# A change to a kernel

A Trainium2 kernel in raw Bass. Each change is traced through the code before it is run; then its result is given, and at the end why.

## The inputs

From the reference program:

~~~python
D_MODEL = 1024
BATCH = 1
SEQ = 256
DEPTH = 2
DEC_BATCH = 8
DEC_SEQ = 1
PAST_LEN = 2048
PAGE_SIZE = 128
D_CONV = D_MODEL // 2
CONV_W = 3
RET_HEADS = 4
RET_DK = 128
RET_DV = 128
D_RET = RET_HEADS * RET_DK
RET_CHUNK = 128
ROPE_BASE = 10000.0
D_FF = 3584
N_EXPERTS = 8
TOP_K = 2
D_EXPERT = 3584
D_PLE = 256
EPS = 1e-6
N_IN = 3 * D_CONV + 4 * D_RET + 2 * D_MODEL
N_DENSE = (DEPTH + 1) // 2
N_MOE = DEPTH // 2
kernel_name = "hybrid_conv_retention_moe_decoder_step"
_drawn_inputs = setup_inputs
def setup_inputs(seed: int = 0) -> dict:
    key = jax.random.key(seed)
    ks = jax.random.split(key, 32)
    f32 = jnp.float32
    nrm = lambda k, shape, scale: jax.random.normal(k, shape, f32) * scale
    gain = lambda k, shape: 1.0 + 0.02 * jax.random.normal(k, shape, f32)
    return {
        "x_prompt": nrm(ks[0], (BATCH, SEQ, D_MODEL), 1.0),
        "x_sample": nrm(ks[1], (DEC_BATCH, DEC_SEQ, D_MODEL), 1.0),
        "state_conv": nrm(ks[2], (DEPTH, DEC_BATCH, CONV_W - 1, D_CONV), 1.0),
        "state_ret": nrm(ks[3], (DEPTH, DEC_BATCH, RET_HEADS, RET_DK, RET_DV), 0.1),
        "p_prompt": nrm(ks[4], (DEPTH, BATCH, SEQ, D_PLE), 1.0),
        "p_sample": nrm(ks[5], (DEPTH, DEC_BATCH, DEC_SEQ, D_PLE), 1.0),
        "norm_mix_g": gain(ks[6], (DEPTH, D_MODEL)),
        "w_in": nrm(ks[7], (DEPTH, D_MODEL, N_IN), D_MODEL ** -0.5),
        "conv_w": nrm(ks[8], (DEPTH, CONV_W, D_CONV), CONV_W ** -0.5),
        "w_conv_out": nrm(ks[9], (DEPTH, D_CONV, D_MODEL), D_CONV ** -0.5),
        "w_ret_out": nrm(ks[10], (DEPTH, RET_HEADS * RET_DV, D_MODEL), (RET_HEADS * RET_DV) ** -0.5),
        "w_o": nrm(ks[11], (DEPTH, D_MODEL, D_MODEL), D_MODEL ** -0.5),
        "norm_ffn_g": gain(ks[12], (DEPTH, D_MODEL)),
        "w_dense_gu": nrm(ks[13], (N_DENSE, D_MODEL, 2 * D_FF), D_MODEL ** -0.5),
        "w_dense_down": nrm(ks[14], (N_DENSE, D_FF, D_MODEL), D_FF ** -0.5),
        "w_router": nrm(ks[15], (N_MOE, D_MODEL, N_EXPERTS), D_MODEL ** -0.5),
        "w_exp_gu": nrm(ks[16], (N_MOE, N_EXPERTS, D_MODEL, 2 * D_EXPERT), D_MODEL ** -0.5),
        "w_exp_down": nrm(ks[17], (N_MOE, N_EXPERTS, D_EXPERT, D_MODEL), D_EXPERT ** -0.5),
        "norm_ple_g": gain(ks[18], (DEPTH, D_MODEL)),
        "w_ple": nrm(ks[19], (DEPTH, D_PLE, D_MODEL), D_PLE ** -0.5),
        "w_ple_gate": nrm(ks[20], (DEPTH, D_MODEL, D_MODEL), D_MODEL ** -0.5),
        "norm_final_g": gain(ks[21], (D_MODEL,)),
    }
def setup_inputs(seed=0):
    import zlib
    import numpy as np
    out = dict(_drawn_inputs(seed))
    spreads = {}
    factors = {'norm_ple_g': 5.186, 'norm_final_g': 2.73}
    for name, (base, spread) in spreads.items():
        noise = np.random.default_rng([zlib.crc32(name.encode()), seed]).standard_normal(out[name].shape)
        drawn = base * np.exp(spread * noise) if base else spread * noise
        out[name] = __import__('jax').numpy.asarray(drawn.astype(out[name].dtype))
    for name, factor in factors.items():
        out[name] = (out[name] * factor).astype(out[name].dtype)
    return out
~~~

## The kernel

This version passes the check below. Parts that the changes do not touch are left out, as marked.

~~~python
import numpy as np
import concourse.bass as bass
from concourse import mybir
from contextlib import ExitStack
D = 1024
SEQ = 256
NB = 8
T = SEQ + NB
KT = D // 128
DC = 512
NH = 4
DK = 128
DR = NH * DK
# ... lines 14 to 20 left out
CH = 2048
RAW, CAST = 6, 3
AHEAD = 2
RING = 3
C_ID, C_ONE, C_CENT = 0, 128, 256
# ... lines 26 to 33 stand in the diff
def constants():
    c = np.zeros((128, NCONST), np.float32)
    c[:, C_ID:C_ID + 128] = np.eye(128)
    c[:, C_ONE:C_ONE + 128] = 1.0
    c[:, C_CENT:C_CENT + 128] = np.eye(128) - 1.0 / DK
    half = DK // 2
    inv = (10000.0 ** (-np.arange(half) / half)).astype(np.float32)
    pos = np.concatenate([np.arange(SEQ), np.full(NB, PAST)]).astype(np.float32)
    ang = (pos[None, :] * inv[:, None]).astype(np.float32).astype(np.float64)
    c[:half, C_COS:C_COS + T] = np.cos(ang)
    c[half:, C_COS:C_COS + T] = np.cos(ang)
    c[:half, C_SIN:C_SIN + T] = np.sin(ang)
    c[half:, C_SIN:C_SIN + T] = -np.sin(ang)
    m = np.arange(128)[:, None]
    l = np.arange(SEQ)[None, :]
    s = DK ** -0.5
    for h in range(NH):
        lg = float(np.log(np.float32(GAMMA[h])))
        d = np.where(l >= m, np.exp(np.maximum(l - m, 0) * lg), 0.0) * s
# ... lines 53 to 59 stand in the diff
    return c
def chunk_bases():
    b, at = [], 0
    for l in range(DEPTH):
        s = {}
# ... lines 65 to 91 left out
GAIN = {0: 0, 3: 8, 1: 16, 4: 24, 2: 32, 5: 40, 6: 48}
CONVW = 56
def program(nc, A, O):
# ... lines 95 to 98 left out
    with es:
        def sb(name, shape, dt=F32):
            return es.enter_context(nc.sbuf_tensor(name, shape, dt))
        def sem(name):
            return es.enter_context(nc.semaphore(name))
        raw = sb("raw", [128, RAW, CH])
        whi = sb("whi", [128, CAST, CH], F32R)
        wlo = sb("wlo", [128, CAST, CH], F32R)
        x = sb("x", [128, KT, T])
        xh = sb("xh", [128, KT * T], F32R)
        xl = sb("xl", [128, KT * T], F32R)
        z = sb("z", [128, 28 * T])
        con = sb("con", [128, NCONST])
        idr = sb("idr", [128, 128], F32R)
        vec = sb("vec", [128, 80])
        cst = sb("cst", [128, DEPTH, 4, 16])
        ph = sb("ph", [128, 4, T], F32R)
        pl = sb("pl", [128, 4, T], F32R)
        ub = sb("ub", [128, 4, 2 + SEQ])
        us = sb("us", [128, 4, NB])
        cbt = sb("cbt", [128, 4, 18])
        rstd = sb("rstd", [128, T])
        sq = sb("sq", [128, T])
        sacc = sb("sacc", [128, T])
        FR = 28 * T
        fr_at = nc.sbuf_usable_end - FR * 4
        fr_at -= fr_at % 32
        fr = nc.alloc_sbuf_tensor_at("fr", [128, FR], F32R, offset=fr_at)
        scr = nc.alloc_sbuf_tensor_at("scr", [128, 20 * T], F32, offset=fr_at + 8 * T * 4)
        PS = es.enter_context(nc.psum_tensor("PS", [128, 8, 512], F32))
        ident = con[:, C_ID:C_ID + 128]
        ones = con[:, C_ONE:C_ONE + 128]
        centre = con[:, C_CENT:C_CENT + 128]
        cos = con[:, C_COS:C_COS + T]
# ... lines 133 to 139 stand in the diff
        zt = z[:, :].rearrange("p (t c) -> p t c", c=T)
        frt = fr[:, :].rearrange("p (t c) -> p t c", c=T)
        xht = xh[:, :].rearrange("p (t c) -> p t c", c=T)
        xlt = xl[:, :].rearrange("p (t c) -> p t c", c=T)
        xtok = z[0:TT, 0:3 * D].rearrange("p (t f) -> p t f", t=3)
        ptok = scr[0:TT, 0:3 * 512].rearrange("p (t f) -> p t f", t=3)
        vrow = z[0:56, 4608:4736]
        wrow = z[0:24, 5760:5888]
        crow = z[0:16, 4736:4736 + 1024].rearrange("p (l f) -> p l f", l=DEPTH)
        CBt, CCt, CHt = zt[:, 0:4, :], zt[:, 4:8, :], zt[:, 8:12, :]
        Qt, Kt, Vt, Gt = zt[:, 12:16, :], zt[:, 16:20, :], zt[:, 20:24, :], zt[:, 24:28, :]
# ... lines 151 to 158 stand in the diff
        diag = scr[0:TT, 1056:2112].rearrange("p (n c) -> p n c", c=TT)
        gdiag = scr[:, 0:1024].rearrange("p (k c) -> p k c", k=KT)
        frs = sb("frs", [TT, 3, 3])
        FIN_BANK = ((3, 4), (5, 6), (7, 0))
        gstat = scr[0:TT, 5184:5208].rearrange("p (a n) -> p a n", a=2)
        htok_h = fr[0:TT, 0:3072].rearrange("p (t f) -> p t f", t=3)
        htok_l = fr[0:TT, 3072:6144].rearrange("p (t f) -> p t f", t=3)
        actT_h, actT_l = fr[:, 6144:6656], fr[:, 6656:7168]
        gx = z[:, 3072:3072 + D]
        gh, gl = xh[:, 0:D], xl[:, 0:D]
        yh, yl = xh[:, D:2 * D], xl[:, D:2 * D]
        sel = ph[0:TT, 0:2, :].rearrange("p a t -> p (a t)")[:, 0:384].rearrange("p (i s) -> p i s", i=3)
        selT = pl[:, 0, :]
# ... lines 172 to 179 stand in the diff
        srs = sb("srs", [128, 1])
        passes = sb("passes", [1, 2], I32)
        idx = sb("idx", [TT, 3, 8], U32)
        raw_landed = [sem(f"raw_landed{i}") for i in range(RAW)]
# ... lines 184 to 187 left out
        tile_ready, tile_taken = sem("tile_ready"), sem("tile_taken")
# ... lines 189 to 198 left out
        rope_ready, bank3_ready, vT_ready, ktok_ready, vtok_ready = (
            sem("rope_ready"), sem("bank3_ready"), sem("vT_ready"), sem("ktok_ready"), sem("vtok_ready"))
# ... lines 201 to 205 left out
        o_ready, o_taken, os_taken, cent_ready, oc_ready, osq_ready, og_ready = (
            sem("o_ready"), sem("o_taken"), sem("os_taken"), sem("cent_ready"), sem("oc_ready"),
            sem("osq_ready"), sem("og_ready"))
# ... lines 209 to 231 left out
                                                       sem("lgT_done"), sem("count_ready"))
        sq_root = sb("sq_root", [128, T])
        nwt = sb("nwt", [128, T])
        epsb = sb("epsb", [128, 1])
# ... lines 236 to 241 stand in the diff
            if norm in (3, 6):
                return x_ready, 8 * (norm // 3 - 1) + j + 1
            base = {0: 1, 1: TB[0]["o"], 2: TB[0]["down1"], 4: TB[1]["o"]}[norm]
            return tile_taken, base + j + 1
# ... lines 246 to 287 left out
        def _(sp):
# ... lines 289 to 294 left out
            sp.dma_start(con[:, 0:256], A["constants"][:, 0:256]).then_inc(in_id, 16)
# ... lines 296 to 298 left out
            sp.dma_start(xtok[0:SEQ - 2 * TT, 2, :], xp[2 * TT:SEQ, :]).then_inc(in_x, 16)
            sp.dma_start(xtok[SEQ - 2 * TT:TT, 2, :], xs).then_inc(in_x, 16)
            def rows(w, nk):
                return w.rearrange("(k p) n -> p k n", p=128)[:, 0:nk, :]
            for l in range(DEPTH):
                b = CB[l]
                win = rows(A["w_in"][l], 8)
                if l == 0:
                    for i in range(14):
                        load(b["in"] + i, win[:, :, 256 * i:256 * i + 256])
                        if i == 1:
                            sp.dma_start(con[:, 256:], A["constants"][:, 256:]).then_inc(in_con, 16)
# ... lines 311 to 357 left out
            for i in range(3):
                for hf, half in enumerate((out_left, out_right)):
# ... lines 360 to 363 left out
                    else:
                        sp.dma_start(O["y_prompt"][0, 2 * TT:SEQ, cols], xtok[0:80, 2, cols]).then_inc(out_sent, 16)
# ... lines 366 to 368 left out
        def _(pool):
# ... lines 370 to 374 left out
            def squares(norm):
                tiles = {0: 5, 5: 5, 6: 6}.get(norm, KT)
                for j in range(tiles):
# ... lines 378 to 382 left out
                    else:
                        link(pool.tensor_tensor(sq[:, :], x[:, j, :], x[:, j, :], ALU.mult))
                        ins = pool.tensor_tensor(sacc[:, :], sacc[:, :], sq[:, :], ALU.add)
# ... lines 386 to 394 left out
            pool.dma_start(ptok[0:80, 2, :].rearrange("p (l f) -> p l f", l=2), pp[2 * TT:SEQ]).then_inc(in_p, 16)
# ... lines 396 to 400 left out
            for l in range(DEPTH):
# ... lines 402 to 415 left out
                pool.wait_ge(tile_taken, t["in"] + 12)
# ... lines 417 to 419 left out
                pool.tensor_tensor(ub[:, :, 2:2 + SEQ], CCt[:, :, 0:SEQ], CHt[:, :, 0:SEQ], ALU.mult).then_inc(u_ready, 1)
                pool.tensor_tensor(us[:, :, :], CCt[:, :, SEQ:T], CHt[:, :, SEQ:T], ALU.mult).then_inc(u_ready, 1)
# ... lines 422 to 426 left out
                pool.tensor_copy(cbt[:, :, 0:2], ub[:, :, SEQ:SEQ + 2]).then_inc(pad_done, 1)
                pool.tensor_copy(new[:, :, :, 0], old[:, :, :, 1]).then_inc(pad_done, 1)
                pool.tensor_copy(new[:, :, :, 1], us[:, :, :]).then_inc(pad_done, 1)
                pool.wait_ge(pad_done, 1 + 3 * (l + 1))
# ... lines 431 to 436 stand in the diff
                for h in range(NH):
                    r = 4 * l + h
                    pool.wait_ge(s_new, 2 * r + 2)
                    pool.dma_start(O["ret_sample"][l, :, h, :, :].rearrange("b d e -> d b e"),
                                   St[r % 2].rearrange("p (b e) -> p b e", b=8)).then_inc(s_sent[r % 2], 16)
                    if h + 2 < NH:
# ... lines 443 to 450 left out
                for j in range(KT):
                    pool.wait_ge(tile_taken, t["ret"] + j + 1)
# ... lines 453 to 463 left out
        def dense_act(act, cast, root, split_x):
            b, t = CB[0], TB[0]
            def pair(q, c, tile, turns=0):
                gb = ffn_tiles(q)[0]
                cast(c + AHEAD, turns)
                act.wait_ge(tile_taken, tile + 2 + 12 * turns)
                nc.scalar.activation(gb, gb, ACT.Silu).then_inc(f_silu, 1)
                cast(c + 1 + AHEAD, turns)
            def hi(q, pos, turns=0):
                act.wait_ge(f_act, 1 + q + 3 * turns)
                dst = frt[:, ds(turns * 6 + 2 * pos, 2), :]
                nc.scalar.activation(dst, ffn_tiles(q)[2], ACT.Copy).then_inc(f_hi, 1)
            for hf in range(2):
                c0 = b["ffn"] + 22 * hf
                t0 = t[f"gu{hf}"]
                if hf == 0:
                    cast(c0 + AHEAD)
                    root(1)
                    act.wait_ge(tile_taken, t0 + 2)
# ... lines 483 to 486 left out
                with act.Fori(0, 2) as it:
                    for q in range(3):
                        pair(7 * hf + 1 + q, c0 + 2 + 2 * q, t0 + 4 + 4 * q, it)
                        hi(7 * hf + q, q, it)
                hi(7 * hf + 6, 6)
                for i in range(8):
                    cast(c0 + 14 + i + AHEAD)
                    if hf == 1 and i > 0:
                        split_x(2, (i - 1,))
            split_x(2, (7,))
        def ple_act(act, cast, root, split_x, l, turns=0):
# ... lines 498 to 500 left out
            def sigmoids(i):
                for j in (2 * i, 2 * i + 1):
                    act.wait_ge(tile_taken, t["pg"] + j + 1)
                    nc.scalar.activation(zt[:, 8 + j, :], zt[:, 8 + j, :], ACT.Sigmoid).then_inc(psig, 1)
            for i in range(4):
# ... lines 506 to 509 left out
                if last and i == 1:
                    for k in range(KT):
                        nc.scalar.activation(gdiag[:, k, :], ident, ACT.Copy,
                                             scale=vec[:, GAIN[6] + k:GAIN[6] + k + 1]).then_inc(gdiag_done, 1)
# ... lines 514 to 522 left out
        def moe_act(act, cast, root, split_x):
            b = CB[1]["ffn"]
            act.wait_ge(in_wr, 16)
            nc.scalar.activation(wrh[:, :], wrr[:, :], ACT.Copy).then_inc(wr_hi, 1)
            act.wait_ge(logit_ready, 1)
            nc.scalar.activation(rt[:, 0:3], PS[0:TT, 7, 24:27], ACT.Sqrt, bias=epsb[0:TT, :],
                                 scale=1.0 / D).then_inc(route_act, 1)
            def token(i):
                act.wait_ge(tok_ready, 2 * i + 1)
                nc.scalar.activation(htok_h[:, i // 2, 512 * (i % 2):512 * (i % 2) + 512],
                                     PS[0:TT, 3 + i % 2, :], ACT.Copy).then_inc(tokh_done, 1)
# ... lines 534 to 537 left out
            def gathered(it):
                act.wait_ge(gath_ready, it * 2 + 1)
                nc.scalar.activation(gx[:, 0:512], PS[:, 5, :], ACT.Copy).then_inc(gx_left, 1)
            def turned(it):
                for i in range(2):
                    act.wait_ge(gT_ready, it * 2 + i + 1)
                    nc.scalar.activation(gh[:, 512 * i:512 * i + 512], PS[:, 5 + i, :], ACT.Copy).then_inc(gh_done, 1)
            def gate(m):
                act.wait_ge(g_ready, m + 1)
                nc.scalar.activation(sgm, PS[:, 2, :], ACT.Silu, scale=srs[:, 0:1]).then_inc(sg_done, 1)
            def hi(m):
                act.wait_ge(aT_ready, m + 1)
                nc.scalar.activation(actT_h, PS[:, 4, :], ACT.Copy).then_inc(aTh_done, 1)
            def outputs(it):
                act.wait_ge(y_ready, it + 1)
                for i in range(2):
                    nc.scalar.activation(yh[:, 512 * i:512 * i + 512], PS[:, i, :], ACT.Copy,
                                         scale=sgate[:, 0:1]).then_inc(yh_done, 1)
# ... lines 556 to 608 left out
        def _(act):
            def cast(c, turns=0):
# ... lines 611 to 613 left out
                nc.scalar.activation(whi[:, c % CAST, :], raw[:, c % RAW, :], ACT.Copy).then_inc(hi_done, 1)
            def split_x(norm, tiles=range(KT)):
                for j in tiles:
                    act.wait_ge(*x_at(norm, j))
                    nc.scalar.activation(xht[:, j, :], x[:, j, :], ACT.Copy,
                                         scale=vec[:, GAIN[norm] + j:GAIN[norm] + j + 1]).then_inc(xh_ready, 1)
            def root(norm):
# ... lines 621 to 624 left out
                nc.scalar.activation(sq_root[:, :], PS[:, 3, 0:T], ACT.Sqrt, bias=epsb[:, :],
                                     scale=1.0 / D).then_inc(root_ready, 1)
# ... lines 627 to 633 left out
            nc.scalar.activation(idr[:, :], ident, ACT.Copy).then_inc(idr_done, 1)
            act.wait_ge(eps_done, 1)
            act.wait_ge(tile_taken, 1)
# ... lines 637 to 640 left out
            for l in range(DEPTH):
# ... lines 642 to 645 left out
                for i in range(1, 14):
                    cast(b["in"] + i + AHEAD)
                    if l == 0 and i == 2:
                        act.wait_ge(p_ready, 1)
                        nc.scalar.activation(ph[:, :, :], PS[:, 4:8, 0:T], ACT.Copy).then_inc(p_hi, 1)
                act.wait_ge(a32, l + 1)
                nc.scalar.activation(fr[:, 0:4 * T], CHt, ACT.Copy).then_inc(a_hi, 1)
# ... lines 653 to 656 left out
                nc.scalar.activation(cout, PS[0:18, 7, 0:512], ACT.Copy).then_inc(cout_ready, 1)
                def sigmoids(s):
                    for n in (2 * s - 4, 2 * s - 3):
                        act.wait_ge(tile_taken, t["gate"] + n + 1)
                        g = gate_tile(n)
                        nc.scalar.activation(g, g, ACT.Sigmoid).then_inc(gsig, 1)
                for s in range(SLOTS):
                    if s < NH:
                        h = s
                        act.wait_ge(bank3_ready, 6 * l + s + 1)
# ... lines 667 to 673 stand in the diff
                    if 1 <= s < NH + 1:
                        act.wait_ge(o_ready, 4 * l + s)
                        nc.scalar.activation(so[:, s - 1, :], PS[:, 5, 384:512], ACT.Copy).then_inc(so_ready, 1)
                        nc.scalar.activation(Qt[:, s - 1, 0:SEQ], PS[:, 5, 0:SEQ], ACT.Copy).then_inc(o_taken, 1)
                    if s == 6:
                        act.wait_ge(cent_ready, l + 1)
                        nc.scalar.activation(Qt, PS[:, 4:8, 0:T], ACT.Copy).then_inc(oc_ready, 1)
                    if s == 7:
                        act.wait_ge(var_ready, l + 1)
                        nc.scalar.activation(gstat[:, 0, :], PS[0:TT, 3, 0:12], ACT.Sqrt, bias=epsb[0:TT, :],
                                             scale=1.0 / DK).then_inc(groot_ready, 1)
# ... lines 685 to 689 left out
                    if s == 8:
                        act.wait_ge(r32, l + 1)
                        nc.scalar.activation(fr[:, 0:4 * T], Qt, ACT.Copy).then_inc(r_hi, 1)
# ... lines 693 to 697 left out
                def m_round(j):
                    act.wait_ge(m32, 8 * l + j + 1)
                    nc.scalar.activation(frt[:, 8 + j, :], zt[:, j, :], ACT.Copy).then_inc(m_hi, 1)
                def take_pw(j):
                    p = t["pw"] + j
                    act.wait_ge(tile_ready, p + 1)
                    nc.scalar.activation(zt[:, 20 + j, :], PS[:, p % RING, 0:T], ACT.Copy).then_inc(tile_taken, 1)
# ... lines 705 to 708 left out
                act.wait_ge(tile_taken, t["pw"])
# ... lines 710 to 726 left out
            nc.scalar.activation(frs[:, 0, :], PS[0:TT, 1, 0:3], ACT.Sqrt, bias=epsb[0:TT, :],
                                 scale=1.0 / D).then_inc(root_ready, 1)
            act.wait_ge(frs_ready, 1)
            for i in range(3):
                act.wait_ge(finT_ready, 1)
                nc.scalar.activation(xtok[:, i, 0:512], PS[0:TT, FIN_BANK[i][0], :], ACT.Copy,
                                     scale=frs[:, 1, i:i + 1]).then_inc(out_left, 1)
        def dense_dve(dve, v, cast, recip, take, split_x):
# ... lines 735 to 749 left out
            def product(q, p, turns=0):
                gb, ub_, ab = ffn_tiles(q)
                dve.wait_ge(f_silu, q + 1 + 3 * turns)
                dve.wait_ge(tile_taken, p + 4 + 12 * turns)
                v.tensor_tensor(ab, gb, ub_, ALU.mult).then_inc(f_act, 1)
            def rest(q, pos, turns=0):
# ... lines 756 to 758 left out
                v.tensor_tensor(frt[:, ds(turns * 6 + 14 + 2 * pos, 2), :], ab,
                                frt[:, ds(turns * 6 + 2 * pos, 2), :].bitcast(F32), ALU.subtract).then_inc(f_lo, 1)
            for hf in range(2):
# ... lines 762 to 768 left out
                for i in range(8):
# ... lines 770 to 774 left out
                    v.tensor_tensor(x[:, i, :], PS[:, p % RING, 0:T], x[:, i, :], ALU.add).then_inc(tile_taken, 1)
                    dve.wait_ge(tile_taken, p + 1)
# ... lines 777 to 801 left out
        def moe_dve(dve, v, cast, recip, take, split_x, link, n_chain, newton, more_squares):
            b = CB[1]["ffn"]
            dve.wait_ge(wr_hi, 1)
            v.tensor_tensor(wrl[:, :], wrr[:, :], wrh[:, :].bitcast(F32), ALU.subtract).then_inc(wr_lo, 1)
# ... lines 806 to 833 left out
            v.tensor_tensor(dif, top[:, :, 0:2], top[:, :, 0:1].to_broadcast([TT, 3, 2]),
                            ALU.subtract).then_inc(route_dve, 1)
# ... lines 836 to 876 left out
            v.tensor_scalar(passes[:, 1:2], cnt[:, 9:10], float(NE), -2.0, ALU.mult, ALU.add).then_inc(dve_chain, 1)
# ... lines 878 to 888 left out
            def turned(it):
                for i in range(2):
                    dve.wait_ge(gh_done, it * 2 + i + 1)
                    v.tensor_tensor(gl[:, 512 * i:512 * i + 512], PS[:, 5 + i, :],
                                    gh[:, 512 * i:512 * i + 512].bitcast(F32), ALU.subtract).then_inc(gl_done, 1)
            def outputs(it):
                for i in range(2):
                    dve.wait_ge(yh_done, it * 2 + i + 1)
                    v.scalar_tensor_tensor(yl[:, 512 * i:512 * i + 512], PS[:, i, :], sgate[:, 0:1],
                                           yh[:, 512 * i:512 * i + 512].bitcast(F32),
                                           ALU.mult, ALU.subtract).then_inc(yl_done, 1)
# ... lines 900 to 907 left out
            def lo(m):
                dve.wait_ge(aTh_done, m + 1)
                v.tensor_tensor(actT_l, PS[:, 4, :], actT_h.bitcast(F32), ALU.subtract).then_inc(aTl_done, 1)
# ... lines 911 to 988 left out
        def _(dve):
# ... lines 990 to 995 left out
            def cast(c, turns=0):
                dve.wait_ge(hi_done, RAW * turns + c + 1)
                v.tensor_tensor(wlo[:, c % CAST, :], raw[:, c % RAW, :],
                                whi[:, c % CAST, :].bitcast(F32), ALU.subtract).then_inc(lo_done, 1)
            def split_x(n8, norm, j):
                dve.wait_ge(xh_ready, n8 + j + 1)
                v.scalar_tensor_tensor(xlt[:, j, :], x[:, j, :], vec[:, GAIN[norm] + j:GAIN[norm] + j + 1],
                                       xht[:, j, :].bitcast(F32), ALU.mult, ALU.subtract).then_inc(xl_ready, 1)
# ... lines 1004 to 1027 left out
            def take(p, dst, in1, op=ALU.mult, turns12=0):
                dve.wait_ge(tile_ready, p + 1 + turns12)
                v.tensor_tensor(dst, PS[:, p % RING, 0:T], in1, op).then_inc(tile_taken, 1)
            v.memset(epsb[:, :], EPS).then_inc(eps_done, 1)
            dve.wait_ge(tile_ready, 1)
            v.tensor_copy(vec[:, 0:56], PS[:, 0, 0:56]).then_inc(tile_taken, 1)
            for j in range(KT):
                dve.wait_ge(tile_ready, 2 + j)
                v.tensor_copy(x[:, j, :], PS[:, (1 + j) % RING, 0:T]).then_inc(tile_taken, 1)
                dve.wait_ge(tile_taken, 2 + j)
# ... lines 1038 to 1044 left out
            v.tensor_copy(cst[:, :, :, :].rearrange("p l k c -> p (l k c)"), PS[:, 9 % RING, 0:128]).then_inc(tile_taken, 1)
            cast(1)
            dve.wait_ge(in_con, 16)
            for l in range(DEPTH):
                b, t = CB[l], TB[l]
                mixn = NORM_OF["in", l]
                def w_in(i):
# ... lines 1052 to 1056 left out
                    if l == 0 and i == 2:
                        dve.wait_ge(p_hi, 1)
                        v.tensor_tensor(pl[:, :, :], PS[:, 4:8, 0:T], ph[:, :, :].bitcast(F32), ALU.subtract).then_inc(p_lo, 1)
                def rope(X, half, n):
                    def tab(a, lo):
                        return a[lo:lo + 64, :].unsqueeze(1).to_broadcast([64, 4, T])
                    if half == 0:
                        v.tensor_tensor(rtmp[0:64], X[64:128], tab(sin, 64), ALU.mult).then_inc(dve_chain, 1)
                        n_chain[0] += 1
                        link(v.tensor_tensor(rtmp[64:128], X[0:64], tab(sin, 0), ALU.mult))
                    else:
                        link(v.tensor_tensor(X, X, cos.unsqueeze(1).to_broadcast([128, 4, T]), ALU.mult))
                        v.tensor_tensor(X, X, rtmp, ALU.add).then_inc(rope_ready, 1)
                        dve.wait_ge(rope_ready, n)
                old = cst[:, l, :, :].rearrange("p k (b w) -> p k b w", w=2)
                def conv(tap):
                    for j in range(4):
                        w = vec[:, CONVW + 12 * l + 4 * tap + j:CONVW + 12 * l + 4 * tap + j + 1]
                        yp, ys = CCt[:, j, 0:SEQ], CCt[:, j, SEQ:T]
                        if tap == 2:
                            v.tensor_scalar(yp, ub[:, j, 2:2 + SEQ], w, None, ALU.mult).then_inc(dve_chain, 1)
                            ins = v.tensor_scalar(ys, us[:, j, :], w, None, ALU.mult)
                        else:
                            v.scalar_tensor_tensor(yp, ub[:, j, tap:tap + SEQ], w, yp, ALU.mult, ALU.add).then_inc(dve_chain, 1)
# ... lines 1081 to 1084 left out
                for i in range(14):
# ... lines 1086 to 1094 left out
                    elif i in (11, 12):
                        rope(Kt, i - 11, 2 * l + 2)
                dve.wait_ge(a_hi, l + 1)
                v.tensor_tensor(fr[:, 4 * T:8 * T].rearrange("p (k t) -> p k t", k=4), CHt,
                                frt[:, 0:4, :].bitcast(F32), ALU.subtract).then_inc(a_lo, 1)
# ... lines 1100 to 1103 left out
                for s in range(SLOTS):
                    if 1 <= s < NH + 1:
                        r = 4 * l + s - 1
                        def state(hf):
                            dve.wait_ge(kv_outer, 2 * r + hf + 1)
                            S = St[r % 2][:, 512 * hf:512 * hf + 512]
                            v.scalar_tensor_tensor(S, S, float(np.float32(GAMMA[s - 1])), PS[:, 7, :],
                                                   ALU.mult, ALU.add).then_inc(s_new, 1)
                        dve.wait_ge(s_in[r % 2], 16 * (r // 2 + 1))
                        state(0)
# ... lines 1114 to 1121 stand in the diff
                    if 1 <= s < NH + 1:
                        state(1)
                    if s == 7:
                        dve.wait_ge(groot_ready, l + 1)
                        link(v.reciprocal(gstat[:, 1, :], gstat[:, 0, :]))
                        link(v.tensor_scalar(gstat[:, 0, :], PS[0:TT, 3, 0:12], 1.0 / DK, EPS, ALU.mult, ALU.add))
                        newton(gstat[:, 1, :], gstat[:, 0, :])
                        v.tensor_tensor(diag, ident[0:TT, 0:TT].unsqueeze(1).to_broadcast([TT, 12, TT]),
                                        gstat[:, 1, :].unsqueeze(2).to_broadcast([TT, 12, TT]), ALU.mult).then_inc(diag_ready, 1)
# ... lines 1131 to 1139 left out
                    if s == 9:
                        dve.wait_ge(r32, l + 1)
                        dve.wait_ge(r_hi, l + 1)
                        v.tensor_tensor(fr[:, 4 * T:8 * T].rearrange("p (k t) -> p k t", k=4), Qt,
                                        frt[:, 0:4, :].bitcast(F32), ALU.subtract).then_inc(r_lo, 1)
                    if s < 2:
                        for j in range(4 * s, 4 * s + 4):
                            p = t["conv"] + j
                            dve.wait_ge(tile_ready, p + 1)
                            v.tensor_copy(zt[:, j, :], PS[:, p % RING, 0:T]).then_inc(tile_taken, 1)
# ... lines 1150 to 1152 left out
                def m_rest(j):
                    dve.wait_ge(m_hi, 8 * l + j + 1)
                    v.tensor_tensor(frt[:, 16 + j, :], zt[:, j, :], frt[:, 8 + j, :].bitcast(F32),
                                    ALU.subtract).then_inc(m_lo, 1)
                dve.wait_ge(a_gated, 8 * (l + 1))
                for i in range(2):
                    for j in range(4 * i, 4 * i + 4):
# ... lines 1160 to 1165 left out
                        v.tensor_tensor(rg_, PS[:, p % RING, 0:T], rg_, ALU.mult).then_inc(tile_taken, 1)
# ... lines 1167 to 1171 left out
                dve.wait_ge(tile_taken, t["o"])
                fn = NORM_OF["ffn", l]
                for i in range(4):
# ... lines 1175 to 1177 left out
                    for j in (2 * i, 2 * i + 1):
                        p = t["o"] + j
                        dve.wait_ge(tile_ready, p + 1)
                        v.tensor_tensor(x[:, j, :], PS[:, p % RING, 0:T], x[:, j, :], ALU.add).then_inc(tile_taken, 1)
                        dve.wait_ge(tile_taken, p + 1)
# ... lines 1183 to 1213 left out
        def moe_pe(pe, ready, three, chunk, stat):
            mm = nc.tensor.matmul
# ... lines 1216 to 1230 left out
            def places():
# ... lines 1232 to 1238 left out
                pe.wait_ge(tile_taken, TB[1]["o"] + 8)
# ... lines 1240 to 1302 left out
            def scatter(it, tiles, banks=(5, 6)):
                for j in tiles:
# ... lines 1305 to 1308 left out
                    mm(out, yl[:, 128 * j:128 * j + 128], selT, start=False, stop=True).then_inc(scat_ready, 1)
# ... lines 1310 to 1386 left out
        def _(pe):
            mm = nc.tensor.matmul
            def ready(c, turns=0):
                pe.wait_ge(lo_done, RAW * turns + c + 1)
            def free(p, turns12=0):
                if p >= RING:
                    pe.wait_ge(tile_taken, p - RING + 1 + turns12)
                return PS[:, p % RING, 0:T]
            def three(out, wh, wl, ah, al, first, last, begins=False):
# ... lines 1396 to 1399 left out
                return mm(out, wl, ah, start=False, stop=last)
# ... lines 1401 to 1414 left out
            def stat(norm):
# ... lines 1416 to 1419 left out
                if shared:
                    pe.wait_ge(sq2_ready, 1 + norm // 5)
                    mm(PS[:, 3, 0:T], ones, nwt[:, :], start=True, stop=False)
                mm(PS[:, 3, 0:T], ones, sacc[:, :], start=not shared, stop=True).then_inc(stat_ready, 1)
            pe.wait_ge(in_id, 16)
            pe.wait_ge(in_vec, 64)
            nc.tensor.transpose(PS[:, 0, 0:56], vrow, con[0:56, C_ID:C_ID + 56]).then_inc(tile_ready, 1)
            pe.wait_ge(in_x, 48)
            for j in range(KT):
                out = free(1 + j)
                for i in range(3):
                    ins = nc.tensor.transpose(out[:, TT * i:TT * i + TT], xtok[:, i, 128 * j:128 * j + 128],
                                              con[0:TT, C_ID:C_ID + TT])
# ... lines 1433 to 1435 left out
            nc.tensor.transpose(PS[:, 9 % RING, 128:152], wrow, con[0:24, C_ID:C_ID + 24])
            for l in range(DEPTH):
                for k in range(4):
                    ins = nc.tensor.transpose(PS[:, 9 % RING, (4 * l + k) * 16:(4 * l + k) * 16 + 16],
                                              crow[:, l, 128 * k:128 * k + 128], con[0:16, C_ID:C_ID + 16])
            ins.then_inc(tile_ready, 1)
            for l in range(DEPTH):
# ... lines 1443 to 1448 left out
                if l == 0:
                    pe.wait_ge(in_p, 64)
                    for j in range(4):
                        for i in range(3):
                            ins = nc.tensor.transpose(PS[:, 4 + j, TT * i:TT * i + TT], ptok[:, i, 128 * j:128 * j + 128],
                                                      con[0:TT, C_ID:C_ID + TT])
# ... lines 1455 to 1458 left out
                pe.wait_ge(ms_ready, turn_of(NORM_OF["in", l]) + 1)
                pe.wait_ge(cbt_ready, l + 1)
                pe.wait_ge(p_lo, 1)
                for k in range(4):
# ... lines 1463 to 1473 stand in the diff
                        if r > 0:
# ... lines 1475 to 1481 stand in the diff
                            mm(PS[:, 5, 384:512], ktok[:, 128 * i:128 * i + 128], vtok[:, 128 * i:128 * i + 128],
                               start=i == 0, stop=i == 1)
                        pe.wait_ge(sc_ready, 2 * r + 2)
                        mm(PS[:, 5, 0:256], vtok[:, 0:128], sc[:, 0:256], start=True, stop=False, skip_group_check=True)
                        mm(PS[:, 5, 128:256], vtok[:, 128:256], sc[:, 256:384], start=False, stop=True,
                           skip_group_check=True).then_inc(o_ready, 1)
                        pe.wait_ge(s_new, 2 * r + 1)
                        outer(1)
                    if s < NH + 2:
                        if s > 2:
                            pe.wait_ge(os_taken, 4 * l + s - 2)
# ... lines 1493 to 1499 stand in the diff
                            for i in range(NB):
                                ins = mm(PS[:, 3, 384 + i:385 + i], St[r % 2][:, 128 * i:128 * i + 128],
                                         Qt[:, s - 2, SEQ + i:SEQ + i + 1], start=True, stop=True)
                        ins.then_inc(bank3_ready, 1)
# ... lines 1504 to 1510 stand in the diff
                        pe.wait_ge(os_taken, 4 * l + 4)
                        pe.wait_ge(o_taken, 4 * l + 4)
                        for h in range(NH):
                            ins = mm(PS[:, 4 + h, 0:T], centre, Qt[:, h, :], start=True, stop=True)
                        ins.then_inc(cent_ready, 1)
                    if s == 7:
                        pe.wait_ge(osq_ready, l + 1)
                        for h in range(NH):
                            for i in range(3):
                                ins = mm(PS[0:TT, 3, 3 * h + i:3 * h + i + 1], rtmp[:, h, TT * i:TT * i + TT],
                                         ones[:, 0:1], start=True, stop=True)
                        ins.then_inc(var_ready, 1)
                    if s == 8:
                        pe.wait_ge(diag_ready, l + 1)
                        for h in range(NH):
                            ins = mm(PS[:, 4 + h, 0:T], ones[0:TT, :], diag[:, 3 * h:3 * h + 3, :], start=True, stop=True)
# ... lines 1527 to 1540 left out
                if l == 0:
                    for hf in range(2):
                        c0, t0 = b["ffn"] + 22 * hf, t[f"gu{hf}"]
                        if hf == 0:
# ... lines 1545 to 1551 left out
                        for i in range(8):
                            chunk(c0 + 14 + i, t[f"down{hf}"] + i, 14, 1, frt[:, 0:14, :], frt[:, 14:28, :],
                                  each=(f_lo, [7 * hf + k // 2 + 1 for k in range(14)]) if i == 0 else None)
# ... lines 1555 to 1559 left out
            pe.wait_ge(tile_taken, TB[1]["pg"] + 8)
            for k in range(KT):
                if k == 6:
                    pe.wait_ge(sq_ready, 7)
                    pe.wait_ge(sq2_ready, 4)
                    for i in range(3):
                        for n, part in enumerate((sacc, nwt, sq_root)):
                            ins = mm(PS[0:TT, 1, i:i + 1], part[:, TT * i:TT * i + TT], ones[:, 0:1],
# ... lines 1568 to 1570 left out
                for i in range(3):
                    ins = mm(PS[0:TT, FIN_BANK[i][k // 4], 128 * (k % 4):128 * (k % 4) + 128],
# ... lines 1573 to 1595 left out
~~~

## The check

Each version is built for the chip and then run in the instruction-level simulator with its race detector on. The run must end, and the outputs must be finite and agree with the reference within bounds. A version can fail by a data race, a semaphore race, a deadlock, NaN or inf, wrong values, a read of memory that it has not written, or a refusal by the build. The simulator fills memory that was never written with NaN and refuses most reads of bytes that still belong to an earlier tile.

## Change 1, to the kernel above

~~~diff
--- before.py
+++ after.py
@@ -26,8 +26,9 @@
 C_COS, C_SIN = 384, 384 + T
 C_DEC = C_SIN + T
 C_KD = C_DEC + NH * SEQ
-C_EYE8 = C_KD + NH * 2
-C_IOTA = C_EYE8 + 8
+C_EYE24 = C_KD + NH * 2
+C_M1, C_M2 = C_EYE24 + 8, C_EYE24 + 9
+C_IOTA = C_EYE24 + 10
 C_TRI = C_IOTA + 128
 NCONST = C_TRI + TT
 GAMMA = [1.0 - 2.0 ** (-5.0 - h) for h in range(NH)]
@@ -53,7 +54,9 @@
         c[:, C_DEC + h * SEQ:C_DEC + (h + 1) * SEQ] = d
         for i in range(2):
             c[:, C_KD + 2 * h + i] = np.exp((SEQ - 1 - 128 * i - m[:, 0]) * lg) * s
-    c[:8, C_EYE8:C_EYE8 + 8] = np.eye(8)
+    c[:24, C_EYE24:C_EYE24 + 8] = np.tile(np.eye(8), (3, 1))
+    c[8:16, C_M1] = 1.0
+    c[16:24, C_M2] = s
     c[:, C_IOTA:C_IOTA + 128] = np.arange(128)[None, :]
     t = np.arange(TT)
     c[:TT, C_TRI:C_TRI + TT] = (t[:, None] < t[None, :])
@@ -133,7 +136,8 @@
         sin = con[:, C_SIN:C_SIN + T]
         dec = con[:, C_DEC:C_DEC + NH * SEQ].rearrange("p (h l) -> p h l", h=NH)
         kd = con[:, C_KD:C_KD + 8]
-        eye8 = con[0:8, C_EYE8:C_EYE8 + 8]
+        eye24 = con[0:24, C_EYE24:C_EYE24 + 8]
+        m1, m2 = con[0:24, C_M1:C_M1 + 1], con[0:24, C_M2:C_M2 + 1]
         iota = con[0:TT, C_IOTA:C_IOTA + 128]
         iota8 = con[0:TT, C_IOTA:C_IOTA + 8]
         tri = con[0:TT, C_TRI:C_TRI + TT]
@@ -151,8 +155,8 @@
         rtmp = scr[:, 0:4 * T].rearrange("p (h t) -> p h t", h=4)
         ktok, vtok = scr[:, 0:256], scr[:, 256:512]
         sc = scr[:, 512:896]
-        vd = scr[0:8, 896:1920].rearrange("p (b e) -> p b e", b=8)
-        kss = scr[0:8, 1920:2048]
+        vd = fr[0:24, 8 * T + 896:8 * T + 1920].rearrange("p (b e) -> p b e", b=8)
+        kst = fr[0:24, 8 * T + 1920:8 * T + 2048]
         St = [scr[:, 2112 + 1024 * i:3136 + 1024 * i] for i in range(2)]
         so = scr[:, 4160:4672].rearrange("p (h e) -> p h e", h=4)
         cout = scr[0:18, 4672:5184]
@@ -172,8 +176,9 @@
         sgm, aam = z[:, 0:512], z[:, 512:1024]
         wrr = sb("wrr", [128, 64])
         rt = z[0:TT, 1600:2200]
-        wrh = sb("wrh", [128, 64], F32R)
-        wrl = sb("wrl", [128, 64], F32R)
+        wr2 = sb("wr2", [128, 128], F32R)
+        wrh, wrl = wr2[:, 0:64], wr2[:, 64:128]
+        vst = wr2[0:24, :]
         lgT = z[0:NE, 2400:2400 + T]
         posm = sb("posm", [TT, 3, ITEMS + 1])
         rg = sb("rg", [TT, 3, 2 + ITEMS])
@@ -236,6 +241,7 @@
         sgate = sb("sgate", [128, 1])
         eps_done, pprod = sem("eps_done"), sem("pprod")
         ms_ready = sem("ms_ready")
+        kst_ready, vst_ready, kv_rows = sem("kst_ready"), sem("vst_ready"), sem("kv_rows")
         def x_at(norm, j):
             if norm == 5:
                 return moe_done, 1
@@ -431,6 +437,11 @@
                 pool.nop().then_inc(cbt_ready, 1)
                 pool.wait_ge(y_conv, l + 1)
                 pool.tensor_tensor(CHt, CBt, CCt, ALU.mult).then_inc(a32, 1)
+                pool.wait_ge(rope_ready, 2 * l + 2)
+                pool.wait_ge(tile_taken, t["in"] + 24)
+                for n, X in enumerate((Kt, Vt)):
+                    pool.tensor_copy(sq[:, 96 * n:96 * n + 96].rearrange("p (h c b) -> p h c b", h=NH, c=3),
+                                     X[:, :, SEQ:T].unsqueeze(2).to_broadcast([128, NH, 3, NB])).then_inc(kv_rows, 1)
                 pool.wait_ge(cout_ready, l + 1)
                 pool.dma_start(O["conv_prompt"][l, 0, :, :], cout[0:2, :]).then_inc(cout_sent, 16)
                 pool.dma_start(O["conv_sample"][l].rearrange("b w c -> (b w) c"), cout[2:18, :]).then_inc(cout_sent, 16)
@@ -667,7 +678,7 @@
                         for i in range(2):
                             nc.scalar.activation(ktok[:, 128 * i:128 * i + 128], PS[:, 3, 128 * i:128 * i + 128], ACT.Copy,
                                                  scale=kd[:, 2 * h + i:2 * h + i + 1]).then_inc(ktok_ready, 1)
-                        nc.scalar.activation(kss, PS[0:8, 3, 256:384], ACT.Copy, scale=float(DK ** -0.5)).then_inc(ktok_ready, 1)
+                        nc.scalar.activation(kst, PS[0:24, 3, 256:384], ACT.Copy, scale=m1).then_inc(ktok_ready, 1)
                     if 2 <= s < NH + 2:
                         act.wait_ge(bank3_ready, 6 * l + s + 1)
                         nc.scalar.activation(Qt[:, s - 2, SEQ:T], PS[:, 3, 384:384 + NB], ACT.Copy).then_inc(os_taken, 1)
@@ -1114,8 +1125,15 @@
                     if s < NH:
                         dve.wait_ge(vT_ready, 4 * l + s + 1)
                         v.tensor_copy(vtok, PS[:, 6, 0:256]).then_inc(vtok_ready, 1)
-                        v.tensor_tensor(vd, PS[0:8, 6, 256:384].unsqueeze(1).to_broadcast([8, 8, 128]),
-                                        eye8.unsqueeze(2).to_broadcast([8, 8, 128]), ALU.mult).then_inc(vtok_ready, 1)
+                        v.tensor_scalar(vst, PS[0:24, 6, 256:384], m2, None, ALU.mult).then_inc(vst_ready, 1)
+                        dve.wait_ge(ktok_ready, 12 * l + 3 * s + 3)
+                        v.tensor_tensor(kst, PS[0:24, 3, 256:384], kst.bitcast(F32), ALU.subtract).then_inc(kst_ready, 1)
+                        dve.wait_ge(vst_ready, 8 * l + 2 * s + 1)
+                        v.scalar_tensor_tensor(vst, PS[0:24, 6, 256:384], float(DK ** -0.5), vst.bitcast(F32),
+                                               ALU.mult, ALU.subtract).then_inc(vst_ready, 1)
+                        dve.wait_ge(vst_ready, 8 * l + 2 * s + 2)
+                        v.tensor_tensor(vd, vst.bitcast(F32).unsqueeze(1).to_broadcast([24, 8, 128]),
+                                        eye24.unsqueeze(2).to_broadcast([24, 8, 128]), ALU.mult).then_inc(vtok_ready, 1)
                         dve.wait_ge(score_ready, 4 * l + s + 1)
                         v.tensor_tensor(sc[:, 0:256], PS[:, 4, 0:256], dec[:, s, :], ALU.mult).then_inc(sc_ready, 1)
                         v.tensor_tensor(sc[:, 256:384], PS[:, 4, 256:384], dec[:, s, 0:128], ALU.mult).then_inc(sc_ready, 1)
@@ -1463,11 +1481,13 @@
                     ins = nc.tensor.transpose(PS[0:18, 7, 128 * k:128 * k + 128], cbt[:, k, :], ident)
                 ins.then_inc(cbT_ready, 1)
                 pe.wait_ge(rope_ready, 2 * l + 2)
+                pe.wait_ge(kv_rows, 2 * l + 2)
                 pe.wait_ge(tile_taken, t["in"] + 24)
                 for s in range(SLOTS):
                     if s > 0 and s <= NH:
                         h, r = s - 1, 4 * l + s - 1
                         pe.wait_ge(ktok_ready, 3 * r + 3)
+                        pe.wait_ge(kst_ready, r + 1)
                         pe.wait_ge(vtok_ready, 2 * r + 2)
                         if h == 0:
                             pe.wait_ge(cout_ready, l + 1)
@@ -1475,7 +1495,7 @@
                             pe.wait_ge(s_new, 2 * r)
                             pe.wait_ge(o_taken, r)
                         def outer(hf):
-                            mm(PS[:, 7, :].rearrange("p (b e) -> p b e", b=4), kss, vd[:, 4 * hf:4 * hf + 4, :],
+                            mm(PS[:, 7, :].rearrange("p (b e) -> p b e", b=4), kst, vd[:, 4 * hf:4 * hf + 4, :],
                                start=True, stop=True).then_inc(kv_outer, 1)
                         outer(0)
                         for i in range(2):
@@ -1493,7 +1513,7 @@
                         if s < NH:
                             for i in range(2):
                                 nc.tensor.transpose(PS[:, 3, 128 * i:128 * i + 128], Kt[:, s, 128 * i:128 * i + 128], ident)
-                            ins = nc.tensor.transpose(PS[0:8, 3, 256:384], Kt[:, s, SEQ:T], ident)
+                            ins = nc.tensor.transpose(PS[0:24, 3, 256:384], sq[:, 24 * s:24 * s + 24], ident)
                         if s >= 2:
                             r = 4 * l + s - 2
                             pe.wait_ge(s_new, 2 * r + 2)
@@ -1504,7 +1524,7 @@
                     if s < NH:
                         for i in range(2):
                             nc.tensor.transpose(PS[:, 6, 128 * i:128 * i + 128], Vt[:, s, 128 * i:128 * i + 128], ident)
-                        nc.tensor.transpose(PS[0:8, 6, 256:384], Vt[:, s, SEQ:T], ident).then_inc(vT_ready, 1)
+                        nc.tensor.transpose(PS[0:24, 6, 256:384], sq[:, 96 + 24 * s:120 + 24 * s], ident).then_inc(vT_ready, 1)
                         mm(PS[:, 4, 0:256], Kt[:, s, 0:128], Qt[:, s, 0:256], start=True, stop=True)
                         mm(PS[:, 4, 256:384], Kt[:, s, 128:256], Qt[:, s, 128:256], start=True, stop=True).then_inc(score_ready, 1)
                     if s == 6:
~~~

### Trace

1. Hunks in order.
- Constants: `C_EYE24` (8 columns), `C_M1`, `C_M2`; `C_IOTA` and `NCONST` move up by 2.
- Table: identity tiled three times in rows 0-23, `C_M1` one in rows 8-15, `C_M2` = s in rows 16-23.
- Views `eye24`, `m1`, `m2`.
- `vd` and `kst` become F32R views of `fr`, 24 rows, at the former `scr` columns.
- `wr2` holds `wrh`, `wrl`, and `vst`.
- Semaphores `kst_ready`, `vst_ready`, `kv_rows`.
- Pool: two copies into `sq`, columns 0-191.
- ACT: `kst` from bank 3, scaled by `m1`.
- DVE: four instructions build `kst`, `vst`, `vd`, with a new read of bank 3.
- PE: waits on `kv_rows` and `kst_ready`, `outer` with `kst`, 24-row transposes from `sq` into banks 3 and 6.

2. Is the arithmetic right? The first `kst` is round(k*m1): rows 0-7 give 0, 8-15 give kh, 16-23 give 0. After `PS - kst` the rows hold kh, kl, kh. The first `vst` is round(v*m2): 0, 0, vh, with s applied. After `v*DK**-0.5 - vst` the rows hold vh, vh, vl. Contracting over 24 rows gives kh*vh + kl*vh + kh*vl. `eye24` row p has its one at column p mod 8, so `vd` keeps each sample's own block. The scale sits on v once, and `kst` carries none. Values hold to about the split's precision.

3. Layout of `sq`: `"p (h c b)"` with c=3, b=8 puts head h at 24h. PE reads `sq[:, 24*s:24*s+24]`; s=3 ends at 96. V is at 96+24s to 120+24s; s=3 ends at 192, below T=264. Each transpose yields 24 rows by 128, three copies of the eight samples. It matches.

4. Is `sq` filled from final data? Pool waits `rope_ready >= 2l+2`, the value of the K rope, and `tile_taken >= t["in"]+24`, the count PE itself uses before reading `Vt`. PE waits `kv_rows >= 2l+2`. Overwriting: Pool's later squares come after its `s_new >= 2r+2` loop. For r=4l+3 that needs `outer(1)` at s=4, behind every `sq` transpose on PE. Earlier Pool use of `sq` and `sacc` is for a norm, each of whose instructions Pool waits for before the next.

5. Bytes of `kst` and `vd`. `fr` at 8T+896 is the address of `scr` column 896, so only rows 8-23 are new. `vd` overlaps `rtmp` (0-1055), written by DVE before. `diag` and `ptok` overlap in rows below 88, and already shared rows 0-7; `diag` is written at s=7, after `outer(1)` of head 3. `kst` rewrite at s: ACT waits `bank3_ready >= 6l+s+1`, incremented by PE after `outer(1)` of the previous head. `vd` rewrite waits `vT_ready`, likewise later on PE. Layer 1 meets the FFN use of `fr`, whose matmuls precede the retention on PE. No new hole appears.

6. `vst` shares `wr2` with `wrh`. `wrh` is written only in `moe_act`, after `in_wr`, in layer 1 behind the mixer; the last `vst` read is at s=3. The order follows through PE and the later tiles.

7. Operand legality. `kst` and `vd` are both F32R, with 24 rows at partition 0, output 4x128=512 fp32 in bank 7. DVE instructions have one PSUM input each. `m1` and `m2` are [24,1]. Pool copies SBUF to SBUF only. Every F32R buffer is written as F32R by ACT or DVE. Fine.

8. Space. Printed tensors: raw, whi, wlo 98304; x, xh, xl 25344; z 29568; con 2170*4=8680; idr, vec, cst 1344; ph, pl 8448; ub, us, cbt 4544; rstd, sq, sacc 3168; wrr, wr2, frs 804; sq_root, nwt 2112; fr 29568: 211884. The usable size is about 212992, leaving 1108 for posm, rg, idx and small ones. ITEMS is left out, so the total cannot be closed; growth is 8 bytes in `con` (32 at most with padding), so a refusal is improbable.

9. Counts. `ktok_ready` gains 3 per head: l=0, s=0 waits 3; s=2 waits 9; l=1, s=3 waits 24, the total. `vst_ready` gains 2 per head: waits 1, 2 at s=0 and 15, 16 at l=1, s=3. `kst_ready` waits r+1. All are met by ordered increments.

10. Deadlock? DVE at s waits on ACT's third `ktok_ready`, which needs `bank3_ready` of s. At s=2 PE first waits `s_new >= 2r+2` with r=4l, given by DVE's `state(1)` in s=1. ACT's previous waits include `o_ready` of PE step s-1, fed by `sc_ready` of DVE step s-2. Each edge points back. No cycle. Pool's wait for ropes does not block DVE, since `a32` is posted earlier on Pool.

11. Bank 3 against PE. DVE now reads `PS[0:24, 3, 256:384]`. PE's next write to bank 3 is in step s+1, behind `pe.wait_ge(kst_ready, r + 1)`. At s=3, step 4 waits too, then writes columns 384-391. Closed.

12. Bank 3 against ACT. After the `kst` activation at s, what does ACT do next? For s=0 nothing; for s=1 it reads bank 5. For s=2 and s=3 it meets `act.wait_ge(bank3_ready, 6 * l + s + 1)`, already met, then `nc.scalar.activation(Qt[:, s - 2, SEQ:T], PS[:, 3, 384:384 + NB], ...)`. At l=0, s=2, the third increment brings `ktok_ready` to 9, and DVE is released by exactly that value to read `PS[0:24, 3, 256:384]`. ACT's read of bank 3, partitions 0-127, starts at the same moment. Does anything order them? ACT has no wait on `kst_ready`; DVE has no wait on `os_taken`. PE waits on both only later. Nothing orders the pair.

13. Does it count, being two reads at disjoint columns? The Trainium skill's PSUM page says any two different engines on one bank and quadrant collide, ScalarE read with VectorE read included, whatever the columns, with wrong data returned. Both touch quadrant 0 of bank 3. The previous version had DVE on banks 0 to 2, 4, 6 and 7 here and ACT on 3 and 5. Elsewhere paired reads are chained, as in `gh_done`, or split by bank, as in `FIN_BANK`.

14. Bank 6: only DVE reads it, and PE rewrites it after `vtok_ready >= 2r+2`, the `vd` write. Closed.

15. Weighing: values, counts, lifetimes and progress hold. The one open pair is ACT's `Qt` copy against DVE's `kst` subtraction in bank 3 at s=2 and s=3 of both layers, first met at l=0, s=2. The forecast is an unordered PSUM bank conflict; the doubt is whether the checker reports two reads.

Verdict before the run: it fails with a data race (chance of passing: 30 in 100).

### Result

The version failed with a data race.

~~~text
PsumBankConflict: PSUM bank conflict (core 0): DVE READ(PS) and the earlier Activation READ(PS) both use PSUM bank 3, partitions 0-31, and nothing orders them: the earlier instruction is Activation instruction #49 and engine DVE is only synchronized with Activation instructions through #48.
Prior Instruction I-1414 : ACT Activation wait:S[bank3_ready]>=3 out=[dt.float32@z_set+3424:[[7392, 128], [1, 8]]] in=[dt.float32@PS_set+1920:[[4096, 128], [1, 8]], 0, 1, 0] func=ActivationFunctionType.Copy  update:S[os_taken]++1
Current Instruction I-3054 : DVE TensorTensor wait:S[ktok_ready]>=9 out=[dt.float32r@fr_49_set+4032:[[7392, 24], [1, 128]]] in=[dt.float32@PS_set+1792:[[4096, 24], [1, 128]], dt.float32@fr_49_set+4032:[[7392, 24], [1, 128]]] op=AluOpType.subtract  update:S[kst_ready]++1
~~~

## Trying a fix

Step 12 found this fault, and step 13 the rule: Activation's `Qt` copy (I-1414, `bank3_ready`>=3) and DVE's `kst` subtraction (I-3054, `ktok_ready`>=9) read bank 3 unordered at l=0, s=2. A `kst_ready` wait on ACT at s=2 and s=3 orders every such pair.

~~~diff
--- before.py
+++ after.py
@@ -681,4 +681,6 @@
                         nc.scalar.activation(kst, PS[0:24, 3, 256:384], ACT.Copy, scale=m1).then_inc(ktok_ready, 1)
                     if 2 <= s < NH + 2:
+                        if s < NH:
+                            act.wait_ge(kst_ready, 4 * l + s + 1)
                         act.wait_ge(bank3_ready, 6 * l + s + 1)
                         nc.scalar.activation(Qt[:, s - 2, SEQ:T], PS[:, 3, 384:384 + NB], ACT.Copy).then_inc(os_taken, 1)
~~~

DVE's subtraction raises `kst_ready` to 4l+s+1, so ACT reads bank 3 only afterwards; PE's `kst_ready` wait already covers s=4 and s=5. The subtraction needs ACT's third `ktok_ready` of the same step, posted before the new wait, and nothing later from ACT, so no cycle is visible. No space is added. The remaining risk is a second fault hidden behind this one, in the `fr` or `sq` lifetimes or the split's values. Chance of passing: 85 in 100.

The patched version passed the check.

The run confirms that the `kst_ready` wait orders the pair and that the forecast's fear of a second fault did not come true in the simulator; the patched version was not run on a chip. It is a cure: ACT's `Qt` copy now follows DVE's subtraction. That no cycle arises rested in part on lines of the slots that are left out; the run ended, which answers it. A DVE wait on `os_taken` before the subtraction at s=2 and s=3 would be another place to mend (not run).

## Why change 1 failed

The deciding rule is the Trainium skill's, from its PSUM page: two engines on one bank and quadrant need an order, even when both only read and their columns are disjoint. Before the change, in slots 0 to 5, ACT alone emptied bank 3, in queue order. A chip whose reads overlap can raise `PSUM_COLLISION` and return wrong data, near the edge of the overlap even without the error (not run).

The trace in hindsight. Steps 12 and 13 decided it, and the result settles the doubt in step 15: the checker does report two reads.

Step 14 is false in "only DVE reads it": at `s == 6` ACT copies `PS[:, 4:8, 0:T]`, which includes bank 6. Its conclusion stands, since that copy waits for `cent_ready`.

Step 7 is loose in "one PSUM input each": the instruction that writes `vd` has none, so at most one is what holds, and the legality stands.

The recounts hold: 24 for `ktok_ready`, 15 and 16 for `vst_ready`, 2170 columns of `con`, 211884 bytes. Step 8 rested on the left-out `ITEMS`; the failing version already got as far as the simulator and the patched version adds no memory, so space did fit. Step 6's order "through PE and the later tiles" rested partly on lines not printed.

To carry over. When a change gives a second engine an access to a PSUM bank, look past the producer's increment to the next instruction that the first engine runs on that bank and quadrant; a wait on the earlier instruction does not cover it, and disjoint columns or two reads are no excuse.
